# A change to a kernel

A Trainium2 kernel in raw Bass. Each change is traced through the code before it is run; then its result is given, and at the end why.

## The inputs

From the reference program:

~~~python
D_MODEL = 1024
BATCH = 1
SEQ = 256
DEPTH = 2
GRID_W = 64
CTX_LEN = 256
N_MIXERS = 2
N_GDN_LAYERS = (DEPTH + 1) // 2
N_SWA_LAYERS = DEPTH // 2
GDN_HEADS = 8
GDN_DK = D_MODEL // GDN_HEADS
GDN_DV = GDN_DK
GDN_WIDTH = GDN_HEADS * GDN_DK
GDN_CONV = 5
GDN_CHUNK = 64
GDN_IN_WIDTH = 4 * GDN_WIDTH + 4 * GDN_HEADS
SWA_Q_HEADS = 16
SWA_KV_HEADS = 4
SWA_GROUP = SWA_Q_HEADS // SWA_KV_HEADS
SWA_HEAD_DIM = D_MODEL // SWA_Q_HEADS
SWA_Q_WIDTH = SWA_Q_HEADS * SWA_HEAD_DIM
SWA_KV_WIDTH = SWA_KV_HEADS * SWA_HEAD_DIM
WINDOW = 128
ATTN_BLOCK = 128
ROPE_BASE = 10000.0
ROPE_AXIS_DIM = SWA_HEAD_DIM // 2
PEER_HEADS = 8
N_KEYS = 128
N_EXPERTS = N_KEYS * N_KEYS
PEER_TOPK = 16
PEER_D_KEY = 256
PEER_HALF = PEER_D_KEY // 2
PEER_BLOCK = 128
ADA_CHUNKS = 6
RMS_EPS = 1e-6
NEG_INF = -1e30
F32 = jnp.float32
DEPTH_2 = 1
EPS = 1e-6
ROPE_THETA = 10000.0
NEG = -1e30
M_HEADS = 4
M_DQK = 64
M_DV = 128
M_CHUNK = 64
M_CONV = 4
M_QK = M_HEADS * M_DQK
M_V = M_HEADS * M_DV
def setup_inputs(seed=0):
    out = dict(first_inputs(seed))
    for name, value in second_inputs(seed + 1).items():
        if name != "x":
            out[name + "_2"] = value
    return out
def setup_inputs(seed=0):
    import zlib
    import numpy as np
    out = dict(_drawn_inputs(seed))
    spreads = {}
    factors = {'norm1_g': 3.672,
     'gdn_norm_g': 4.63,
     'swa_sinks': 64.0,
     'norm1_w_2': 4.556,
     'm_conv_b_2': 64.0,
     'm_igate_b_2': 64.0,
     'm_out_norm_w_2': 23.82,
     'q_norm_w_2': 8.0,
     'kcmp_norm_w_2': 41.208,
     'kslc_norm_w_2': 22.202,
     'kwin_norm_w_2': 8.0,
     'cmp_k_pe_2': 50.835,
     'cmp_v_pe_2': 36.863,
     'merge_gate_b_2': 22.861,
     'norm2_w_2': 11.156,
     'ffn_conv_b_2': 22.906}
    for name, (base, spread) in spreads.items():
        noise = np.random.default_rng([zlib.crc32(name.encode()), seed]).standard_normal(out[name].shape)
        drawn = base * np.exp(spread * noise) if base else spread * noise
        out[name] = jnp.asarray(drawn.astype(out[name].dtype))
    for name, factor in factors.items():
        out[name] = (out[name] * factor).astype(out[name].dtype)
    return out
~~~

## The kernel

This version passes the check below. Parts that the changes do not touch are left out, as marked.

~~~python
from contextlib import ExitStack
import numpy as np
import concourse.bass as bass
from concourse import mybir
F32 = mybir.dt.float32
F32R = mybir.dt.float32r
U32 = mybir.dt.uint32
BF16 = mybir.dt.bfloat16
ALU = mybir.AluOpType
ACT = mybir.ActivationFunctionType
AX = mybir.AxisListType
MUL, ADD, SUB, MAX = ALU.mult, ALU.add, ALU.subtract, ALU.max
BIG = 1e30
EPS = 1e-6
RING = 3
MORE, DEEP = 3, 73
# ... lines 17 to 23 stand in the diff
        self.value = 0
        self.after = {}
class Op:
    def __init__(self, ins):
        self.ins = ins
    def then_inc(self, signal, event, by=1):
        signal.value += by
        signal.after[event] = signal.value
        if self.ins is not None:
            self.ins.then_inc(signal.handle, by)
class Queue:
# ... lines 35 to 38 left out
    def wait_ge(self, signal, event):
        if not self.real:
            return
        value = signal.after[event]
        if self.past.get(signal, 0) < value:
            self.e.wait_ge(signal.handle, value)
            self.past[signal] = value
    def drain(self):
        return Op(self.e.drain() if self.real else None)
    def dma(self, dst, src):
        return Op(self.e.dma_start(dst, src) if self.real else None)
class Vec(Queue):
    def tt(self, out, a, b, op):
        return Op(self.e.tensor_tensor(out, a, b, op) if self.real else None)
# ... lines 53 to 74 left out
    def dot(self, out, a, b, acc):
        return Op(self.e.tensor_tensor_reduce(out, a, b, 1.0, 0.0, MUL, ADD, acc) if self.real else None)
# ... lines 77 to 79 left out
    def act(self, out, a, func, bias=0.0, scale=1.0, acc=None):
        if not self.real:
            return Op(None)
        if acc is None:
            return Op(self.e.activation(out, a, func, bias=bias, scale=scale))
        return Op(self.e.activation(out, a, func, bias=bias, scale=scale, accum_out=acc))
# ... lines 86 to 88 left out
    def mm(self, out, l, r, start, stop, skip=False):
        return Op(self.e.matmul(out, l, r, start=start, stop=stop, skip_group_check=skip) if self.real else None)
# ... lines 91 to 93 left out
        self.mm(out, l[0], r[0], start, False, skip=skip)
        self.mm(out, l[0], r[1], False, False, skip=skip)
        return self.mm(out, l[1], r[0], False, stop, skip=skip)
# ... lines 97 to 106 left out
    at, out = 0, {}
# ... lines 108 to 123 left out
def plan(d):
# ... lines 125 to 137 left out
    def ada(n, q):
        src = d["ada"][256 * q:256 * q + 256, 512 * n:512 * n + 512]
        out.append((("ada", n, q), src.rearrange("(c p) n -> p c n", p=128), 1024, True))
    for n in range(4):
        for q in range(4):
            ada(n, q)
# ... lines 144 to 152 stand in the diff
        add("u", 128, (l,))
        add("v", 128, (l,))
# ... lines 155 to 168 left out
    return out
class Memory:
# ... lines 171 to 176 stand in the diff
    def alloc(self, stack, name, shape, dt=F32):
        size = 4
        for n in shape[1:]:
            size *= n
        at = self.at
        self.at = (at + size + 31) // 32 * 32
        assert self.at <= self.top, (name, self.at)
# ... lines 184 to 189 stand in the diff
    def alloc_top(self, name, shape):
# ... lines 191 to 196 stand in the diff
    def hbm(self, name, shape):
        if name not in self.scratch:
            self.scratch[name] = self.nc.dram_tensor(name, shape, F32, kind="Internal").ap()
        return self.scratch[name]
class Signals:
    def __init__(self, nc):
        self.nc = nc
        self.made = {}
    def __call__(self, name):
        if name not in self.made:
            self.made[name] = Signal(self.nc.alloc_semaphore(name))
# ... lines 208 to 211 left out
def program(nc, d):
    mem = Memory(nc)
# ... lines 214 to 220 left out
def issue(nc, d, mem, S, bank, real, ctx):
# ... lines 222 to 226 left out
    alloc = mem.alloc
    def pair(st, name, shape):
        return alloc(st, name + "h", shape, F32R), alloc(st, name + "l", shape, F32R)
    def bc(ap, shape):
        return ap.broadcast_to(shape)
    def v4(ps):
        return ps[:, :].rearrange("p (c t) -> p c t", c=4)
# ... lines 234 to 240 left out
    XT = alloc(ctx, "XT", [128, 8, 512])
# ... lines 242 to 244 left out
    mod = alloc(ctx, "mod", [128, 2, 48, 2])
    gsc = alloc(ctx, "gsc", [128, 2, 2, 8, 2])
    eps = alloc(ctx, "eps", [128, 4])
    hi = alloc(ctx, "hi", [128, AHEAD, 1024], F32R)
    lo = alloc(ctx, "lo", [128, AHEAD, 1024], F32R)
    def sm(name):
        a, w = SMALL[name]
        return small[:, a:a + w]
# ... lines 253 to 266 left out
    stream = plan(d)
    at = {t[0]: i for i, t in enumerate(stream)}
    slots = [ring[:, i, :] for i in range(RING)]
    slots += [mem.alloc_top(f"ring{i}", [128, 1024])[:, :] for i in range(MORE)]
    arrived = [S(f"arrived{i}") for i in range(RING + MORE)]
    s_hi, s_lo_dve, s_lo_pool, s_used = S("hi_ready"), S("lo_ready_dve"), S("lo_ready_pool"), S("tile_used")
    def slot(i):
        return i % (RING + MORE) if i < DEEP else i % RING
    before, pair_of, pair_before = {}, {}, {}
    inside, in_pair = {}, {}
    splits, rank = [], {}
    for i, (_, _, _, whole) in enumerate(stream):
        before[i] = inside.get(slot(i))
        inside[slot(i)] = i
        if not whole:
# ... lines 282 to 284 left out
            rank[i] = len(splits)
            splits.append(i)
# ... lines 287 to 293 stand in the diff
            if j is not None:
                if j in release:
                    sp.wait_ge(*release[j])
# ... lines 297 to 300 left out
            dst = slots[slot(i)][:, 0:w]
            if len(src.shape) == 3:
                dst = dst.rearrange("p (a b) -> p a b", a=src.shape[1])
            sp.dma(dst, src).then_inc(arrived[slot(i)], i, 16)
    release = {}
    split = {"hi": 0, "lo": 0}
    def hi_to(i):
        while split["hi"] < min(rank[i] + AHEAD, len(splits)):
            t = splits[split["hi"]]
            if t > i + REACH:
                break
            split["hi"] += 1
            k, w = pair_of[t], stream[t][2]
            act.wait_ge(arrived[slot(t)], t)
            if pair_before[t] is not None:
                act.wait_ge(s_used, pair_before[t])
            act.cp(hi[:, k, 0:w], slots[slot(t)][:, 0:w]).then_inc(s_hi, t)
    def lo_to(i, last=None):
        while split["lo"] < min(rank[i] + AHEAD, len(splits)):
            t = splits[split["lo"]]
            if t > i + REACH or last is not None and t > last:
                break
            split["lo"] += 1
            k, w = pair_of[t], stream[t][2]
            e = dve if lo_signal(t) is s_lo_dve else pool
            e.wait_ge(s_hi, t)
            e.tt(lo[:, k, 0:w], slots[slot(t)][:, 0:w], hi[:, k, 0:w].bitcast(F32), SUB).then_inc(lo_signal(t), t)
# ... lines 328 to 330 left out
    def proj_pe(tiles, h, a, z, ps, free, ready=None, front=1):
# ... lines 332 to 334 left out
        for c in range(8):
            cs = slice(c * 128, (c + 1) * 128)
# ... lines 337 to 344 left out
        for n in range(front, len(tiles)):
            w = tile(tiles[n])
            free(n)
            for c in range(8):
                cs = slice(c * 128, (c + 1) * 128)
# ... lines 350 to 353 left out
    def down_pe(tiles, rhs, banks):
        for n, i in enumerate(tiles):
            w = tile(i)
            r = rhs(n)
            for m in range(8):
                cs = slice(m * 128, (m + 1) * 128)
# ... lines 360 to 362 left out
    def tok_pe(name, n, steps, h, tiles, ps, free):
        c = 0
        for j, w in enumerate(steps):
            i = at[(name, j)]
            x = tile(i)
            if j == 0:
                for tt in tiles:
                    free(tt)
            for q in range(w):
                ws = (x[0][:, q * n:(q + 1) * n], x[1][:, q * n:(q + 1) * n])
                for tt in tiles:
                    ts = slice(tt * 128, (tt + 1) * 128)
# ... lines 375 to 383 stand in the diff
        ready(c)
        if c >= 2:
            act.wait_ge(s_sum, (name, c - 2))
        act.act(n_sq[c % 2][:, 0:z - a], XT[:, c, a:z], ACT.Square).then_inc(s_sq, (name, c))
    def norm_sum(name, c, a, z, b):
        pe.wait_ge(s_sq, (name, c))
        pe.mm(bank[b][:, 0:z - a], ones, n_sq[c % 2][:, 0:z - a], c == 0, c == 7).then_inc(s_sum, (name, c))
# ... lines 391 to 393 left out
    def norm_high(name, h, a, spans):
        for c in range(8):
            act.wait_ge(s_xn, (name, c))
# ... lines 397 to 405 left out
    def norm_apply(name, h, a, z, spans):
        def low(c):
# ... lines 408 to 412 left out
            op.then_inc(s_xn, (name, "low", c))
        for c in range(8):
            if c >= 3:
                dve.wait_ge(s_xn, (name, "low", c - 3))
            for lo_, hi_, scale, shift in spans:
                v = slice(lo_ - a, hi_ - a)
                op = dve.stt(n_xn[c % 3][:, v], XT[:, c, lo_:hi_], scale[:, c:c + 1], n_rs[:, v], MUL, MUL)
            op.then_inc(s_xn, (name, c))
            if c >= 1:
                low(c - 1)
        low(7)
# ... lines 424 to 430 stand in the diff
        pe.wait_ge(arrived[slot(i)], i)
        for j in range(2):
            op = pe.mm(bank[b][:, :], cond[:, 2 * q + j, :], slots[slot(i)][:, 512 * j:512 * j + 512],
                       q == 0 and j == 0, q == 3 and j == 1)
        op.then_inc(s_used, i)
    def ada_evict(n, b):
        act.wait_ge(s_used, at[("ada", n, 3)])
        if n >= 2:
            act.wait_ge(s_col, n - 2)
        act.cp(rows[n % 2][0:2, :], bank[b][0:2, :]).then_inc(s_row, n)
    def ada_turn(n, b, col):
        pe.wait_ge(s_row, n)
        for k in range(4):
            op = pe.mm(bank[b][:, col + 2 * k:col + 2 * k + 2], rows[n % 2][0:2, k * 128:(k + 1) * 128], ident[0:2, 0:2],
                       True, True)
        op.then_inc(s_col, n)
    def ada_bias(m, z, b, tag):
        dve.tt(mod[:, 0, m:z, :], bank[b][:, 0:2 * (z - m)].rearrange("p (n j) -> p n j", j=2),
               bc(sm("adab0")[:, m:z].unsqueeze(2), (128, z - m, 2)), ADD).then_inc(s_mod, tag)
    def ada_scale(l, q, tag, js=(0, 1)):
        dve.wait_ge(s_mod, tag)
        for j in js:
            op = dve.stt(gsc[:, l, q, :, j], mod[:, l, 24 * q + 8:24 * q + 16, j], 1.0, sm(f"n{q + 1}g{l}"), ADD, MUL)
        op.then_inc(s_mod, (l, q))
# ... lines 455 to 495 left out
    def gdn_project(qT, kT, vT, zT, decay, gc):
# ... lines 497 to 500 left out
        g, beta, Gc, nGc, Gl, cd, eG, bG, kd = decay
        with ExitStack() as st:
# ... lines 503 to 507 left out
            abT = inv[0]
            ab = alloc(st, "g_ab", [128, 4, 32])
# ... lines 510 to 515 stand in the diff
            qk = [qT[:, n, :] for n in range(8)] + [kT[:, n, :] for n in range(8)]
            AB, SUM = 4, 3
            ROOT = (12, 20)
            def tensor():
# ... lines 520 to 538 left out
                for n in proj_pe(w_in, h, 0, 512, lambda n: bank[n % 4], free, normed("g1"), 3):
# ... lines 540 to 563 left out
                    if n == ROOT[0]:
                        pe.wait_ge(s_gate, "Gl")
                    for k in range(2):
# ... lines 567 to 580 stand in the diff
                    act.wait_ge(s_conv, n)
                    dst = (qT, kT, vT)[n // 8][:, n % 8, :].rearrange("p (s t) -> p s t", s=2)
                    act.act(dst, acc[n % 2][:, :, :], ACT.Silu).then_inc(s_silu, n)
# ... lines 584 to 587 left out
                    act.act(sq[j % 2][:, :], qk[j], ACT.Square).then_inc(s_sq, j)
                def root(k):
                    act.wait_ge(s_norm, 8 * k + 7)
                    scale, bias = ((128.0, eps[:, 1:2]), (1.0, eps[:, 0:1]))[k]
                    act.act(inv[k][0:8, :], bank[5][0:8, :], ACT.Sqrt, bias=bias[0:8], scale=scale).then_inc(s_sq, ("root", k))
                for n in range(32):
                    hi_to(w_in[n])
                    if n == 1:
                        act.wait_ge(arrived[slot(i_ab)], i_ab)
                        act.cp(wab[0][:, :, :], raw_ab).then_inc(s_wab, 0)
                    if 1 <= n <= 24:
                        silu(n - 1)
                    if 2 <= n <= 17:
                        square(n - 2)
# ... lines 602 to 609 stand in the diff
                        act.act(ea[:, :], sm("alog"), ACT.Exp).then_inc(s_exp, "ea")
                        act.wait_ge(s_gate, "biased")
                        act.act(tx[1][:, :, :], tx[0][:, :, :], ACT.Abs).then_inc(s_exp, "abs")
# ... lines 613 to 616 left out
                    if n == AB + 7:
                        act.wait_ge(s_gate, "kd")
# ... lines 619 to 624 left out
            def vector():
                norm_apply("g1", h, 0, 512, spans)
                cw = sm("convw")
                full = (128, 4, 16)
                def conv(n):
                    p = bank[n % 4][:, :].rearrange("p (s t) -> p s t", s=2)
                    x = acc[n % 2]
                    dve.wait_ge(s_used, w_in[n])
# ... lines 633 to 636 left out
                    for q in (0, 1, 3, 4):
                        o = q - 2
                        to = slice(max(0, -o), 256 - max(0, o))
                        of = slice(max(0, o), 256 + min(0, o))
                        dve.wait_ge(s_conv, (n, before_))
# ... lines 642 to 647 stand in the diff
                def scale(j):
                    dve.wait_ge(s_norm, ("spread", j))
                    dve.tt(qk[j], qk[j], bank[6 + j % 2][:, :], MUL).then_inc(s_inv, j)
                for n in range(32):
                    lo_to(w_in[n])
                    if n == 1:
                        dve.wait_ge(s_wab, 0)
                        dve.tt(wab[1][:, :, :], raw_ab, wab[0][:, :, :].bitcast(F32), SUB).then_inc(s_gate, "wab")
                    if n < 24:
                        conv(n)
# ... lines 658 to 660 left out
                    if n == AB + 1:
# ... lines 662 to 664 left out
                        dve.tt(tx[0][:, :, :], ab[:, :, 0:16], bc(sm("dtb").unsqueeze(1), full), ADD).then_inc(s_gate, "biased")
                    if n == AB + 3:
                        dve.wait_ge(s_exp, "ln")
                        dve.stt(tx[0][:, :, :], tx[0][:, :, :], 0.0, tx[2][:, :, :], MAX, ADD).then_inc(s_gate, "softplus")
                        dve.wait_ge(s_gate, "softplus")
                        dve.stt(g[:, :, :], tx[0][:, :, :], -1.0, bc(ea[:, :].unsqueeze(1), full), MUL, MUL).then_inc(s_gate, "g")
                    if n == AB + 6:
# ... lines 672 to 677 left out
                        dve.tt(kd[:, :, :], Gl[:, :, :], Gc[:, :, :], SUB).then_inc(s_gate, "kd")
                    if n == AB + 8:
                        dve.wait_ge(s_exp, "eG")
                        dve.tt(bG[:, :, :], eG[:, :, :], beta[:, :, :], MUL)
                    for k in range(2):
                        if n == ROOT[k] - 1:
                            inverse(k)
# ... lines 685 to 699 stand in the diff
        g, beta, Gc, nGc, Gl, cd, eG, bG, kd = decay
        s_mm, s_copy, s_vec, s_mask = S("head_mm"), S("head_copied"), S("head_vec"), S("head_masked")
        with ExitStack() as st:
            def gk(name):
                a, w = GDNC[name]
                return gc[:, a:a + w]
# ... lines 706 to 714 stand in the diff
            cs = [slice(c * 128, (c + 1) * 128) for c in range(4)]
            def parts(hd):
# ... lines 717 to 723 stand in the diff
                    pe.tr(ps[0][:, cs[c]], kT[:, hd, cs[c]], ident)
                    op = pe.tr(ps[1][:, cs[c]], vT[:, hd, cs[c]], ident)
                op.then_inc(s_mm, (hd, "kv"))
                yield True
                for b, x in ((2, kT), (3, qT)):
                    for c in range(4):
                        op = pe.mm(ps[b][:, cs[c]], kT[:, hd, cs[c]], x[:, hd, cs[c]], True, True)
                    op.then_inc(s_mm, (hd, "kk" if b == 2 else "qk"))
                    yield True
                for dr in range(2):
                    pe.wait_ge(s_vec, (hd, "kt") if dr == 0 else (hd, "bv"))
# ... lines 735 to 737 left out
                    op.then_inc(s_mm, (hd, "decay", dr))
# ... lines 739 to 749 left out
                for s in range(1, 7):
                    for dr in range(2):
                        pe.wait_ge(s_mask, (hd, s, dr))
                        pe.wait_ge(s_vec, (hd, "XT", s - 1, dr))
                        if s > 1:
                            pe.wait_ge(s_copy, (hd, "X", s - 1, dr))
                        for c in range(4):
                            op = pe.mm(ps[dr][:, cs[c]], (D)[:, dr, c], XT_[:, dr, c], True, True)
                        op.then_inc(s_mm, (hd, "Y", s, dr))
                    yield True
                    for dr in range(2):
                        pe.wait_ge(s_copy, (hd, "Y", s, dr))
                        if s == 1:
                            pe.wait_ge(s_vec, (hd, "aq", 1))
                        for c in range(4):
                            op = pe.mm(ps[2 + dr][:, cs[c]], X[:, dr, c], DT[:, dr, c], True, True)
                        op.then_inc(s_mm, (hd, "XT", s, dr))
                    yield True
                    if s < 6:
                        for dr in range(2):
                            pe.wait_ge(s_vec, (hd, "XT", s, dr))
                            for c in range(4):
                                op = pe.tr(ps[dr][:, cs[c]], XT_[:, dr, c], ident)
# ... lines 773 to 781 stand in the diff
                for n in range(4):
                    for dr in range(2):
# ... lines 784 to 790 stand in the diff
                        op = pe.mm(b[:, 0:128], XT_[:, dr, c], bv[:, dr, c], True, n == 0)
                        if n:
                            op = pe.mm(b[:, 0:128], X[:, dr, c], D[:, :, n - 1][:, dr], False, True)
                        op.then_inc(s_mm, (hd, "vn", n, dr))
                    yield True
                    for dr in range(2):
                        c = order[dr][n]
                        pe.wait_ge(s_copy, (hd, "vn", n, dr))
# ... lines 799 to 805 stand in the diff
                        if n:
                            op = pe.mm(ps[0][:, cs[c]], D[:, :, n - 1][:, dr], qd[:, dr, c], False, False, skip=True)
# ... lines 808 to 814 stand in the diff
                for _ in range(5):
                    yield True
                for dr in range(2):
                    col = dr * 8 + hd
# ... lines 819 to 822 left out
                    op.then_inc(s_copy, (hd, "D", dr))
# ... lines 824 to 832 left out
                for s in range(1, 7):
                    for dr in range(2):
                        act.wait_ge(s_mm, (hd, "Y", s, dr))
                        if s == 1:
                            act.wait_ge(s_vec, (hd, "aq", dr))
                        act.cp(DT[:, dr], v4(ps[dr])).then_inc(s_copy, (hd, "Y", s, dr))
                    yield True
                    yield True
                    if s < 6:
                        for dr in range(2):
                            act.wait_ge(s_mm, (hd, "flip", s, dr))
                            act.cp(X[:, dr], v4(ps[dr])).then_inc(s_copy, (hd, "X", s, dr))
                        yield True
                for dr in range(2):
                    act.wait_ge(s_mm, (hd, "w", dr))
                    act.cp(X[:, dr], v4(ps[2 + dr]), scale=-1.0).then_inc(s_copy, (hd, "w", dr))
                    yield True
                for n in range(4):
                    for dr in range(2):
                        act.wait_ge(s_mm, (hd, "vn", n, dr))
                        act.cp(vn[:, n % 2, dr], ps[1 + dr][:, 0:128]).then_inc(s_copy, (hd, "vn", n, dr))
# ... lines 854 to 860 stand in the diff
                    if hd >= 2:
                        dve.wait_ge(s_mm, (hd - 2, "o", 3, 1))
                    dve.tt(D[:, dr], v4(ps[dr]), bc(gk(m1).unsqueeze(1), full), ADD)
                    dve.tt(DT[:, dr], v4(ps[dr]), bc(gk(m2).unsqueeze(1), full), SUB).then_inc(s_vec, (hd, "DT", dr))
                def strict(dr):
                    col = dr * 8 + hd
                    dve.wait_ge(s_copy, (hd, "D", dr))
                    dve.wait_ge(s_mm, (hd, "kk"))
                    for c in range(4):
                        op = dve.stt(LM[:, dr, c], ps[2][:, cs[c]], beta[:, c, col:col + 1], D[:, dr, c], MUL, MUL)
                    op.then_inc(s_vec, (hd, "LM", dr))
                def queries(dr):
                    dve.wait_ge(s_copy, (hd, "decayed", dr))
                    dve.wait_ge(s_mm, (hd, "qk"))
                    dve.tt(aq[:, dr], v4(ps[3]), DT[:, dr], MUL).then_inc(s_vec, (hd, "aq", dr))
                    dve.wait_ge(s_copy, (hd, "eG", dr))
                    dve.tt(qd[:, dr], qd[:, dr], qT[:, hd, :].rearrange("p (c t) -> p c t", c=4), MUL).then_inc(s_vec, (hd, "qd", dr))
                def first(dr):
# ... lines 879 to 887 left out
                for dr in range(2):
                    col = dr * 8 + hd
# ... lines 890 to 912 left out
                for s in range(1, 7):
                    yield True
                    for dr in range(2):
                        dve.wait_ge(s_mm, (hd, "XT", s, dr))
                        dve.tt(XT_[:, dr], XT_[:, dr], v4(ps[2 + dr]), SUB).then_inc(s_vec, (hd, "XT", s, dr))
# ... lines 918 to 930 stand in the diff
                        for dr in range(2):
                            c = order[dr][n]
                            col = dr * 8 + hd
                            b = ps[3 if dr == 0 else 1]
                            dve.wait_ge(s_mm, (hd, "S", n, dr))
                            if n == 0:
                                op = dve.cp(D[:, :, n][:, dr], b[:, 0:128])
                            else:
                                dve.wait_ge(s_vec, (hd, "S", n - 1, dr))
                                op = dve.stt(D[:, :, n][:, dr], D[:, :, n - 1][:, dr], cd[:, c, col:col + 1],
                                             b[:, 0:128], MUL, ADD)
                            op.then_inc(s_vec, (hd, "S", n, dr))
                    yield True
# ... lines 944 to 954 stand in the diff
                    yield True
                    yield True
# ... lines 957 to 960 left out
                for s in range(2, 7):
                    yield True
                    for dr in range(2):
                        pool.wait_ge(s_mm, (hd, "Y", s - 1, dr))
# ... lines 965 to 982 left out
    def gdn_norms(st, name, srcs, scales, then=None, finish=()):
# ... lines 984 to 1027 left out
    def gdn_out(O, zT):
        s_oh, s_ol, s_add = S("gdn_out_hi"), S("gdn_out_lo"), S("gdn_added")
        first = at[("gdn_out", 0)]
        with ExitStack() as st:
# ... lines 1032 to 1037 left out
            def low(n):
# ... lines 1039 to 1046 left out
            g0, g1 = mods(0, 0, 0)[2], mods(0, 0, 1)[2]
# ... lines 1048 to 1106 left out
    def peer_up(l, nt, name, h, A, G, R, ga, groups):
        s_keys, s_q, s_score, s_top = S("keys_loaded"), S("query_copied"), S("score_sum"), S("routed")
        s_pick, s_exp, s_turn = S("picked"), S("gate_exp"), S("route_turned")
        s_both, s_mm, s_put = S("gate_columns"), S("gates_product"), S("gates_put")
# ... lines 1111 to 1119 left out
        first = scr(8192)
# ... lines 1121 to 1147 left out
        wq = [at[("wq", l, i)] for i in range(16)]
# ... lines 1149 to 1157 left out
        last = max(i for i in behind if behind[i])
        assert sum(len(x) for x in behind.values()) == n_groups
        fetch = min(last + 4, 126)
        def tensor():
# ... lines 1162 to 1185 left out
            for i in range(128):
# ... lines 1187 to 1192 left out
                for c in range(8):
                    cs = slice(c * 128, (c + 1) * 128)
# ... lines 1195 to 1354 left out
        def low():
# ... lines 1356 to 1363 left out
    def peer_down(l, nt, name, Ag, Gg, av, halves, groups, then, late):
        s_act, s_res = S("expert_act"), S("expert_added")
        after, b_sum = then
# ... lines 1367 to 1373 left out
        def tensor():
            for i in range(128):
# ... lines 1376 to 1378 left out
                for m in range(8):
                    if i == 0 and 4 <= m // per:
                        pe.wait_ge(S("expert_gelu"), (name, 120 + m // per))
                    cs = slice(m * 128, (m + 1) * 128)
# ... lines 1383 to 1431 left out
    def ada_late(st):
        s_load = [S(f"late_loaded{i}") for i in range(4)]
        s_row, s_silu, s_dot = S("late_cond_loaded"), S("late_cond"), S("late_dot")
        row = alloc(st, "late_row", [128, 2, 1024])
        tiles = [alloc(st, f"late_w{i}", [128, 1024]) for i in range(4)]
        rest = [alloc(st, f"late_out{i}", [128, 512])[:, :].bitcast(BF16) for i in range(2)]
        dots = alloc(st, "late_dots", [128, 80])
# ... lines 1439 to 1443 left out
        def load(i):
            if i == 0:
                act.dma(row[:, :, :], d["crow"]).then_inc(s_row, 0, 16)
            if i == 4:
                act.wait_ge(s_row, 0)
                act.act(row[:, :, :], row[:, :, :], ACT.Silu).then_inc(s_silu, 0)
            if i % 2 == 0 and i < 112:
# ... lines 1451 to 1457 stand in the diff
                if k == 0:
                    dve.wait_ge(s_silu, 0)
                dve.wait_ge(s_load[k % 4], k)
                for j, col in enumerate(used[k]):
                    if col >= 2:
                        dve.wait_ge(s_dot, col - 2)
                    dve.dot(rest[col % 2], tiles[k % 4][:, :], row[:, j, :], dots[:, col:col + 1]).then_inc(s_dot, col)
            if i == 118:
                dve.wait_ge(s_dot, 79)
                dve.tt(mod[:, 0, 40:48, :], dots[:, 0:16].rearrange("p (m j) -> p m j", j=2),
                       bc(sm("adab0")[:, 40:48].unsqueeze(2), (128, 8, 2)), ADD)
                dve.tt(mod[:, 1, 0:16, :], dots[:, 16:48].rearrange("p (m j) -> p m j", j=2),
                       bc(sm("adab1")[:, 0:16].unsqueeze(2), (128, 16, 2)), ADD)
                dve.tt(mod[:, 1, 16:48, 0], dots[:, 48:80], sm("adab1")[:, 16:48], ADD).then_inc(s_mod, "late")
                ada_scale(1, 0, "late")
                ada_scale(1, 1, "late", (0,))
        return load, dot
    def swa():
        s_load, s_raw, s_rot, s_sin = S("swa_constants"), S("swa_copied"), S("swa_rotated"), S("swa_swapped")
        s_qk, s_vec, s_exp, s_add = S("swa_mm"), S("swa_vec"), S("swa_act"), S("swa_added")
        first = at[("swa_in", 0)]
        out = at[("swa_out", 0)]
        W = 5
# ... lines 1481 to 1680 left out
    def hybrid():
        with ExitStack() as st:
            c_ = alloc(st, "b_c", [128, NNSAC])
            s_load = S("nsa_constants")
# ... lines 1685 to 1720 left out
    def hybrid_project(st, h, t, bk):
        s_out, s_conv, s_silu = S("hybrid_copied"), S("hybrid_conv"), S("hybrid_silu")
        s_sq, s_mm, s_vec = S("heads_square"), S("heads_mm"), S("heads_vec")
# ... lines 1724 to 1735 left out
        cs, ec = t["cs"], t["ec"]
        s_load = S("nsa_constants")
        four = (128, 2, 4)
        tiles = [at[("w_in2", n)] for n in HYBRID_FIRST]
# ... lines 1740 to 1963 left out
    def attend(st, h, t, bk, hmp, on):
        s_mem = S("memory_vec")
        s_qk, s_vec, s_act = S("attend_mm"), S("attend_vec"), S("attend_act")
        s_out, s_gates = S("gates_copied"), S("sparse_act")
        mqk, mv, vsw, hm, mo, cs, ec = (t[n] for n in ("mqk", "mv", "vsw", "hm", "mo", "cs", "ec"))
        nq, ks, kw, kcm, vcm, gates = (t[n] for n in ("nq", "ks", "kw", "kcm", "vcm", "gates"))
        W = 6
# ... lines 1971 to 2021 left out
        def memory_dve(hd):
            u = hd
            z = mst[:, hd]
            D, s = sc[u % W][:, 0:384], sc[u % W][:, 384:768]
# ... lines 2026 to 2073 left out
        def memory_act(hd):
            u = hd
            z = mst[:, hd]
            D, out = sc[u % W][:, 0:384], bank[6 + u % 2]
# ... lines 2078 to 2233 left out
    def merge(t, hmp, on):
        s_y, s_yh, s_add = S("merged"), S("merged_hi"), S("merge_added")
        s_vec, s_act = S("attend_vec"), S("attend_act")
        gm = t["gm"]
        with ExitStack() as st:
# ... lines 2239 to 2244 left out
            def tensor():
# ... lines 2246 to 2249 left out
                def row(n):
# ... lines 2251 to 2272 left out
            def vector():
# ... lines 2274 to 2279 left out
                def low(m):
# ... lines 2281 to 2297 left out
    def mlp():
# ... lines 2299 to 2302 left out
        with ExitStack() as st:
# ... lines 2304 to 2351 left out
            def vector():
# ... lines 2353 to 2359 left out
                def low(n):
# ... lines 2361 to 2400 left out
def constants():
# ... lines 2402 to 2404 left out
    cst = {"ident": np.eye(128), "ones": np.ones((128, 128)), "bones": (part // 64 == free // 64) * 1.0,
           "iota": np.tile(i, (128, 1)) * 1.0, "hot": np.tile(np.arange(15) == 7, (128, 1)) * 1.0}
# ... lines 2407 to 2447 left out
def layout(x):
# ... lines 2449 to 2485 left out
    pick2 = np.concatenate([np.concatenate([nh[c], nh[4 + c]]) for c in range(4)])
    fm = np.concatenate([w2[:, 0:512], w2[:, 1024:1536], w2[:, 1544:2056][:, pick2], w2[:, 2056:2184],
                         w2[:, 2184:2312], w2[:, 2312:2440], w2[:, 2568:2696], w2[:, 2848:4896]], 1)
    tok = np.concatenate([w2[:, 2440:2568], w2[:, 2696:2824], w2[:, 1536:1544], w2[:, 2824:2848]], 1)
    cst, gd, swc, nsc = constants()
    def w1(w):
# ... lines 2492 to 2499 stand in the diff
        "keys": a["peer_sub_keys"].reshape(2, 16, 128, 128).transpose(0, 3, 1, 2).reshape(2, 128, 2048),
        "u": a["peer_u"].reshape(2, 128, 128, 8, 128).transpose(0, 1, 4, 3, 2).reshape(2, 128, 128, 1024),
        "v": a["peer_v"].reshape(2, 128, 128, 1024),
        "swa_in": up(np.concatenate([sw[:, pick], sw[:, 1024:1280]], 1)), "swa_v": sw[:, 1280:1536],
# ... lines 2504 to 2523 left out
~~~

## The check

Each version is built for the chip and then run in the instruction-level simulator with its race detector on. The run must end, and the outputs must be finite and agree with the reference within bounds. A version can fail by a data race, a semaphore race, a deadlock, NaN or inf, wrong values, a read of memory that it has not written, or a refusal by the build. The simulator fills memory that was never written with NaN and refuses most reads of bytes that still belong to an earlier tile.

## Change 1, to the kernel above

~~~diff
--- before.py
+++ after.py
@@ -17,7 +17,7 @@
 AHEAD = 3
 REACH = 4
 HYBRID_FIRST = (12, 13, 8, 9, 10, 11, 14, 15, 0, 1, 2, 3)
-ADA_BEHIND = ((), (0,), (1,), (2, 3))
+ADA_BEHIND = range(4, 28)
 class Signal:
     def __init__(self, handle):
         self.handle = handle
@@ -144,9 +144,9 @@
     out.append((("gdn_ab",), d["gdn_ab"].rearrange("(c p) n -> p c n", p=128), 256, True))
     for n in range(32):
         add("gdn_in", 32, order=[n])
-        if 4 <= n < 28:
-            for q in ADA_BEHIND[n % 4]:
-                ada(4 + (n - 4) // 4, q)
+        if n in ADA_BEHIND:
+            k = n - ADA_BEHIND[0]
+            out.append((("adat", k), d["adat"][k], 1024, True))
     add("gdn_out", 8)
     def peer(l):
         add("wq", 16, (l,))
@@ -171,6 +171,7 @@
     def __init__(self, nc):
         self.nc = nc
         self.scratch = {}
+        self.offset = {}
         self.free_top()
         self.at = (nc.sbuf_base + 63) // 64 * 64
         self.made = {}
@@ -184,6 +185,7 @@
         stack.callback(self.back, at)
         if name not in self.made:
             self.made[name] = self.nc.alloc_sbuf_tensor_at(name, list(shape), dt, offset=at)
+            self.offset[name] = at
         return self.made[name]
     def back(self, at):
         self.at = at
@@ -191,6 +193,10 @@
         self.top -= 4 * shape[1]
         if name not in self.made:
             self.made[name] = self.nc.alloc_sbuf_tensor_at(name, list(shape), F32, offset=self.top)
+        return self.made[name]
+    def over(self, name, shape, first):
+        if name not in self.made:
+            self.made[name] = self.nc.alloc_sbuf_tensor_at(name, list(shape), F32, offset=self.offset[first])
         return self.made[name]
     def free_top(self):
         self.top = self.nc.sbuf_usable_end // 64 * 64
@@ -287,7 +293,7 @@
     def whole(i):
         return stream[i][3]
     def lo_signal(i):
-        return s_lo_pool if stream[i][0][0] in ("wq", "u") else s_lo_dve
+        return s_lo_pool if stream[i][0][0] in ("gdn_in", "wq", "u") else s_lo_dve
     def sync():
         for i, (_, src, w, _) in enumerate(stream):
             j = before[i]
@@ -375,9 +381,11 @@
                     op = pe.mm3(ps(tt)[:, 0:n], (h[0][:, c + q, ts], h[1][:, c + q, ts]), ws, c + q == 0, c + q == 7)
             op.then_inc(s_used, i)
             c += w
-    n_sq = [alloc(ctx, f"n_sq{i}", [128, 512]) for i in range(2)]
+    n_sq2 = alloc(ctx, "n_sq", [128, 1024])
+    n_sq = [n_sq2[:, 512 * i:512 * i + 512] for i in range(2)]
     n_rs = alloc(ctx, "n_rs", [128, 512])
-    n_xn = [alloc(ctx, f"n_xn{i}", [128, 512]) for i in range(3)]
+    n_xn3 = alloc(ctx, "n_xn", [128, 1536])
+    n_xn = [n_xn3[:, 512 * i:512 * i + 512] for i in range(3)]
     s_sq, s_sum, s_rs = S("norm_square"), S("norm_sum"), S("norm_scale")
     s_xn, s_hh = S("norm_scaled"), S("norm_hi")
     def norm_square(name, c, a, z, ready):
@@ -424,7 +432,8 @@
     def normed(name):
         return lambda c: pe.wait_ge(s_xn, (name, "low", c))
     s_cond, s_row, s_col, s_mod = S("cond_ready"), S("ada_row"), S("ada_column"), S("ada_params")
-    cond = mem.alloc_top("cond", [128, 1024])[:, :].rearrange("p (c j) -> p c j", c=8)
+    cond_ = mem.alloc_top("cond", [128, 1024])
+    cond = cond_[:, :].rearrange("p (c j) -> p c j", c=8)
     rows = n_xn[0:2]
     def ada_pe(n, q, b):
         i = at[("ada", n, q)]
@@ -510,6 +519,10 @@
             wab = pair(st, "g_wab", [128, 8, 32])
             tx = [alloc(st, f"g_t{i}", [128, 4, 16]) for i in range(3)]
             ea = alloc(st, "g_ea", [128, 16])
+            dots = alloc(st, "g_dots", [128, 48])
+            row = (n_sq2[:, :], n_xn3[:, 0:1024])
+            rest = [cond_[:, 512 * j:512 * j + 512].bitcast(BF16) for j in range(2)]
+            s_row2, s_rows, s_dot = S("cond_rows_loaded"), S("cond_rows"), S("ada_dot")
             w_in = [at[("gdn_in", n)] for n in range(32)]
             i_ab = at[("gdn_ab",)]
             raw_ab = slots[slot(i_ab)][:, 0:256].rearrange("p (c n) -> p c n", n=32)
@@ -567,14 +580,6 @@
                         if n - ROOT[k] in range(4):
                             spread(8 * k + 2 * (n - ROOT[k]))
                             spread(8 * k + 2 * (n - ROOT[k]) + 1)
-                    m = 4 + (n - 4) // 4
-                    if 4 <= n < 28:
-                        for q in ADA_BEHIND[n % 4]:
-                            if q == 0 and m > 4:
-                                pe.wait_ge(s_mod, ("block", m - 1))
-                            ada_pe(m, q, 4)
-                    if 8 <= n <= 28 and n % 4 == 0:
-                        ada_turn(m - 1, 4, 0)
             def scalar():
                 norm_high("g1", h, 0, spans)
                 def silu(n):
@@ -602,8 +607,15 @@
                     if n >= 24:
                         act.wait_ge(s_used, w_in[n])
                         act.act(zT[:, n - 24, :], bank[n % 4][:, :], ACT.Silu).then_inc(s_silu, ("z", n))
-                    if 8 <= n <= 28 and n % 4 == 0:
-                        ada_evict(3 + (n - 4) // 4, 4)
+                    if n == 1:
+                        act.wait_ge(s_xn, ("g1", "low", 7))
+                        for j in range(2):
+                            act.dma(row[j], d["crow"][:, j, :]).then_inc(s_row2, j, 16)
+                    if n == 3:
+                        act.wait_ge(s_row2, 1)
+                        for j in range(2):
+                            op = act.act(row[j], row[j], ACT.Silu)
+                        op.then_inc(s_rows, 0)
                     if n == AB + 2:
                         act.wait_ge(s_gate, "ab")
                         act.act(beta[:, :, :], ab[:, :, 16:32], ACT.Sigmoid).then_inc(s_exp, "beta")
@@ -642,6 +654,15 @@
                         dve.stt(x[:, :, to], p[:, :, of], cw[:, 5 * n + q:5 * n + q + 1], x[:, :, to], MUL,
                                 ADD).then_inc(s_conv, (n, q) if q < 4 else n)
                         before_ = q
+                def dot(k):
+                    i = at[("adat", k)]
+                    dve.wait_ge(s_rows, 0)
+                    dve.wait_ge(arrived[slot(i)], i)
+                    for j in range(2):
+                        if k:
+                            dve.wait_ge(s_dot, (k - 1, j))
+                        col = 2 * k + j
+                        dve.dot(rest[j], slots[slot(i)], row[j], dots[:, col:col + 1]).then_inc(s_dot, (k, j))
                 def inverse(k):
                     dve.wait_ge(s_sq, ("root", k))
                     dve.rcp(inv[k][0:8, :], inv[k][0:8, :]).then_inc(s_inv, ("inverse", k))
@@ -685,15 +706,18 @@
                         if n - ROOT[k] in range(4):
                             scale(8 * k + 2 * (n - ROOT[k]))
                             scale(8 * k + 2 * (n - ROOT[k]) + 1)
-                    if 8 <= n <= 28 and n % 4 == 0:
-                        m = 3 + (n - 4) // 4
-                        dve.wait_ge(s_col, m)
-                        ada_bias(4 * m, 4 * m + 4, 4, ("block", m))
-                ada_scale(0, 1, ("block", 9))
+                    if n - 1 in ADA_BEHIND:
+                        dot(n - 1 - ADA_BEHIND[0])
+                dve.wait_ge(s_dot, (23, 1))
+                dve.tt(mod[:, 0, 16:40, :], dots[:, :].rearrange("p (n j) -> p n j", j=2),
+                       bc(sm("adab0")[:, 16:40].unsqueeze(2), (128, 24, 2)), ADD).then_inc(s_mod, "dots")
+                ada_scale(0, 1, "dots")
             tensor()
             scalar()
             vector()
             release[i_ab] = (s_gate, "wab")
+            for k in range(24):
+                release[at[("adat", k)]] = (s_dot, (k, 1))
             meet("gdn_in")
     def gdn_heads(qT, kT, vT, decay, gc):
         O = vT
@@ -706,9 +730,11 @@
             for e in (dve, pool):
                 e.wait_ge(S("gdn_constants"), 0)
             sets = []
+            kdec = mem.over("g_kd", [128, 4, 2, 4, 128], "hi")
             for w in range(2):
                 B = [alloc(st, f"g_b{w}{i}", [128, 2, 4, 128]) for i in range(8)]
-                sets.append((B, v4(n_sq[w]), n_xn[w][:, :].rearrange("p (n d t) -> p n d t", n=2, d=2)))
+                B += [kdec[:, 2 * w], kdec[:, 2 * w + 1]]
+                sets.append((B, n_sq[w].rearrange("p (c t) -> p c t", c=4), n_xn[w].rearrange("p (n d t) -> p n d t", n=2, d=2)))
             full = (128, 4, 128)
             order = ((2, 3, 0, 1), (3, 2, 1, 0))
             tri = ("triF", "triB")
@@ -717,7 +743,7 @@
                 B, kt, vn = sets[hd % 2]
                 return (*B, kt, vn, bank[4 * (hd % 2):4 * (hd % 2) + 4])
             def tensor(hd):
-                D, DT, LM, X, XT_, bv, aq, qd, kt, vn, ps = parts(hd)
+                D, DT, LM, X, XT_, bv, aq, qd, kb, kl, kt, vn, ps = parts(hd)
                 if hd >= 2:
                     pe.wait_ge(s_vec, (hd - 2, "out"))
                 for c in range(4):
@@ -773,9 +799,10 @@
                             op.then_inc(s_mm, (hd, "flip", s, dr))
                         yield True
                 for dr in range(2):
-                    pe.wait_ge(s_vec, (hd, "kbg", dr))
+                    pe.wait_ge(s_mask, (hd, "kb", dr))
+                    pe.wait_ge(s_vec, (hd, "XT", 6, dr))
                     for c in range(4):
-                        op = pe.mm(ps[2 + dr][:, cs[c]], LM[:, dr, c], XT_[:, dr, c], True, True)
+                        op = pe.mm(ps[2 + dr][:, cs[c]], kb[:, dr, c], XT_[:, dr, c], True, True)
                     op.then_inc(s_mm, (hd, "w", dr))
                     yield True
                 first = True
@@ -784,7 +811,7 @@
                         c = order[dr][n]
                         if n == 0:
                             pe.wait_ge(s_copy, (hd, "w", dr))
-                            pe.wait_ge(s_vec, (hd, "kd", 1))
+                            pe.wait_ge(s_mask, (hd, "kl", 1))
                         else:
                             pe.wait_ge(s_vec, (hd, "S", n - 1, 1))
                         b = ps[1 + dr]
@@ -799,7 +826,7 @@
                         if n < 3:
                             if dr == 1:
                                 pe.wait_ge(s_copy, (hd, "vn", n, 0))
-                            pe.mm(ps[3 if dr == 0 else 1][:, 0:128], DT[:, dr, c], vn[:, n % 2, dr], True,
+                            pe.mm(ps[3 if dr == 0 else 1][:, 0:128], kl[:, dr, c], vn[:, n % 2, dr], True,
                                   True).then_inc(s_mm, (hd, "S", n, dr))
                         op = pe.mm(ps[0][:, cs[c]], vn[:, n % 2, dr], aq[:, dr, c], first, False, skip=True)
                         first = False
@@ -808,7 +835,7 @@
                         op.then_inc(s_mm, (hd, "o", n, dr))
                     yield True
             def scalar(hd):
-                D, DT, LM, X, XT_, bv, aq, qd, kt, vn, ps = parts(hd)
+                D, DT, LM, X, XT_, bv, aq, qd, kb, kl, kt, vn, ps = parts(hd)
                 def eg(dr):
                     act.wait_ge(s_vec, (hd, "DT", dr))
                     act.act(qd[:, dr], v4(ps[dr]), ACT.Exp).then_inc(s_copy, (hd, "eG", dr))
@@ -854,7 +881,7 @@
                     yield True
                     yield True
             def vector(hd):
-                D, DT, LM, X, XT_, bv, aq, qd, kt, vn, ps = parts(hd)
+                D, DT, LM, X, XT_, bv, aq, qd, kb, kl, kt, vn, ps = parts(hd)
                 def decays(dr):
                     dve.wait_ge(s_mm, (hd, "decay", dr))
                     m1, m2 = ("U", "L") if dr == 0 else ("L", "U")
@@ -918,13 +945,8 @@
                     yield True
                     if s < 6:
                         yield True
-                for dr in range(2):
-                    col = dr * 8 + hd
-                    dve.wait_ge(s_vec, (hd, "XT", 6, 1))
-                    dve.wait_ge(s_mask, (hd, 6, 1))
-                    dve.tt(LM[:, dr], kt[:, :, :], bc(bG[:, :, col:col + 1], full), MUL).then_inc(s_vec, (hd, "kbg", dr))
-                    dve.tt(DT[:, dr], kt[:, :, :], bc(kd[:, :, col:col + 1], full), MUL).then_inc(s_vec, (hd, "kd", dr))
-                    yield True
+                yield True
+                yield True
                 for n in range(4):
                     yield True
                     if n < 3:
@@ -944,11 +966,19 @@
                 dve.wait_ge(s_mm, (hd, "o", 3, 1))
                 dve.cp(O[:, hd, :], ps[0][:, :]).then_inc(s_vec, (hd, "out"))
             def masks(hd):
-                D, DT, LM, X, XT_, bv, aq, qd, kt, vn, ps = parts(hd)
+                D, DT, LM, X, XT_, bv, aq, qd, kb, kl, kt, vn, ps = parts(hd)
                 def level(s, dr):
                     pool.tt(D[:, dr], LM[:, dr], bc(gk(f"m{dr}{s}").unsqueeze(1), full), MUL).then_inc(s_mask, (hd, s, dr))
-                for _ in range(7):
-                    yield True
+                for _ in range(3):
+                    yield True
+                pool.wait_ge(s_vec, (hd, "kt"))
+                if hd >= 2:
+                    pool.wait_ge(s_mm, (hd - 2, "o", 3, 1))
+                for x, decays, name in ((kb, bG, "kb"), (kl, kd, "kl")):
+                    for dr in range(2):
+                        col = dr * 8 + hd
+                        pool.tt(x[:, dr], kt[:, :, :], bc(decays[:, :, col:col + 1], full), MUL).then_inc(s_mask, (hd, name, dr))
+                        yield True
                 for dr in range(2):
                     pool.wait_ge(s_vec, (hd, "LM", dr))
                     level(0, dr)
@@ -1451,7 +1481,7 @@
                 k = i // 2
                 if k >= 4:
                     act.wait_ge(s_dot, used[k - 4][-1])
-                act.dma(tiles[k % 4][:, :], d["adat"][k]).then_inc(s_load[k % 4], k, 16)
+                act.dma(tiles[k % 4][:, :], d["adat"][24 + k]).then_inc(s_load[k % 4], k, 16)
         def dot(i):
             if i % 2 == 0 and 6 <= i < 118:
                 k = (i - 6) // 2
@@ -2492,8 +2522,8 @@
         return w.reshape(4, 4, 128, 256).transpose(0, 2, 1, 3).reshape(4, 128, 1024)
     out = {
         "small": small, "cst": cst, "gdnc": gd, "swac": swc, "nsac": nsc, "xT": xt,
-        "ada": a["ada_w"][0][:, 0:5120],
-        "adat": np.concatenate([a["ada_w"][0].T[5120:6144], a["ada_w"][1].T]).reshape(56, 128, 1024),
+        "ada": a["ada_w"][0][:, 0:2048],
+        "adat": np.concatenate([a["ada_w"][0].T[2048:6144], a["ada_w"][1].T]).reshape(80, 128, 1024),
         "crow": np.broadcast_to(np.stack([a["c"][0], a["c_ctx"]])[None], (128, 2, 1024)),
         "gdn_in": up(win[:, 0:4096]), "gdn_ab": win[:, 4096:4128], "gdn_out": up(a["gdn_w_out"][0]),
         "wq": np.stack([up(a["peer_w_query"][l]) for l in range(2)]),
~~~

### Trace

1. Hunks in order.
 - `ADA_BEHIND = range(4, 28)`; `plan` emits one `("adat", k)` tile after each `gdn_in` n in 4..27.
 - `Memory.offset` and `Memory.over`: a second SBUF tensor at the offset of an existing one.
 - `lo_signal`: `gdn_in` low halves move to Pool, on `s_lo_pool`.
 - `n_sq`, `n_xn` become slices of `n_sq2` [128,1024] and `n_xn3` [128,1536]. `cond_` keeps the unshaped handle.
 - `gdn_project`: new `g_dots` [128,48], `row`, `rest`, and signals `cond_rows_loaded`, `cond_rows`, `ada_dot`. PE, ACT and DVE ada blocks on bank 4 are removed; `dot(k)` and a `mod[:, 0, 16:40]` write are added; `adat` tiles enter `release`.
 - `gdn_heads`: `kdec = mem.over("g_kd", [128, 4, 2, 4, 128], "hi")` gives `kb` and `kl`. DVE products into `LM` and `DT` become Pool products, signalled on `s_mask`.
 - `ada_late` reads `adat[24 + k]`; `layout` widens `adat` to 80 tiles and narrows `ada` to 2048 columns.

2. Stream count. 16 ada, 1 ab, 32 gdn_in and 24 adat make 73, equal to `DEEP`. For n from 4 to 28, `gdn_in` n is tile 13+2n and `adat` k is 22+2k. `gdn_in` 31 is tile 72, and `gdn_out` 0 and 1 are tiles 73 and 74. The old stream also had 24 extra tiles, so the slot switch stays in place.

3. Layout. Columns 2048..5119 of `ada_w[0]` are 24 tiles, matching `mod` columns 16..39. `ada_late` starts at tile 24, column 5120, which is `mod` column 40; its last tile is 24+55 = 79. Both agree. The four retained ada blocks need columns 0..2047, which the narrowed `ada` has.

4. Could the tile ring deadlock? ACT at n=11 runs `hi_to(w_in[11])`, tile 35, and splits as far as tile 39. SP must first load tile 38 (adat 8), whose slot held tile 32 (adat 5), released by `(s_dot, (5, 1))`. DVE issues `dot(5)` at n=10, where the printed waits need ACT iterations no later than 10. At n=5, `dot(0)` needs `s_rows`, incremented by ACT at n=3. No cycle appears in the printed lines.

5. Are `row` and `rest` free? ACT loads `row` after `act.wait_ge(s_xn, ("g1", "low", 7))`, so DVE has reached the final low part, and the norm squares were summed before `n_rs` existed. Earlier use of `rows` fed the modulation that this norm uses. `cond` is read by `ada_pe` for blocks 0..3, whose result also precedes the norm. `rest[j]` is 1024 BF16 over 512 floats, fitting the dot shape, and `dve.wait_ge(s_dot, (k - 1, j))` orders its rewrites. The definition of `sq` is left out, so nothing is claimed about it. The final bias waits for `(23, 1)`, and `ada_scale` waits for `"dots"`.

6. Pool low halves. `e.wait_ge(s_hi, t)` follows ACT's wait for `s_used` of the previous pair holder, so Pool does not overwrite a pair that PE still reads. SBUF operands are legal for GpSimd, and the Trainium skill's page "GPSIMD Engine Reference" assigns fixed partitions to each core, so an elementwise subtraction crosses none.

7. Pool products in heads. `kb` and `kl` wait for `(hd, "kt")`, and for `(hd - 2, "o", 3, 1)` before reuse of the set. PE waits for `(hd, "kb", dr)` and `(hd, "kl", 1)`; since Pool increments in issue order with one counter, the latter value covers `kl` 0. Three yields plus four equal the old seven. `kt` is not rewritten for hd+2 before PE passes `(hd, "out")`, which lies after the `kl` wait. The heads themselves are consistent.

8. What bytes does `kdec` take? 4·2·4·128 = 4096 floats, 16384 bytes per partition, starting at `hi`. `hi` is 3·1024·4 = 12288 bytes, and `lo` is allocated next at a 32-byte multiple. Thus `g_kd` covers all of `hi[:, 0..2]` and `lo[:, 0]`. Two sets of 8192 bytes are both used, by even and odd heads.

9. Is anything live in `hi` during the heads? In `gdn_project`, `scalar` runs `hi_to(w_in[n])` for every n to 31, without a limit. The loop is `while split["hi"] < min(rank[i] + AHEAD, len(splits))`. The non-whole tiles before 73 are exactly the 32 `gdn_in` tiles, so `rank[72]` = 31 and the bound is 34. Split entries 32 and 33 are the `gdn_out` tiles 73 and 74, provided those tiles are non-whole as `add` makes `gdn_in`. The break `t > i + REACH` tests 73 and 74 against 76 and does not stop it.

10. Can these copies run? Tile 73 uses slot 1, last held by tile 67; tile 74 uses slot 2, last held by tile 68 = adat 23, released by `dot(23)` at DVE n=28. Both arrive. ACT then executes `act.cp(hi[:, k, 0:w], ...)`, and `lo_to(w_in[31])` writes their low halves. So two weight tiles for `gdn_out` sit in the pair buffers when `meet("gdn_in")` is passed.

11. Does anything rebuild them? `split["hi"]` only increments, so a later `hi_to(first)` starts beyond both tiles. The exact `pair_of` line is left out, but every possible k lies inside the overwritten `hi`; if k is rank modulo 3, tile 73 has k=2 and tile 74 has k=0, the latter losing its low half too. Pool then writes `kb` and `kl` for heads 0..7 over them.

12. Which symptom? The pair writes precede `meet("gdn_in")`; Pool writes follow `(hd, "kt")`. PE consumes `kb` and `kl` by waits before its own queue reaches `gdn_out`, so the bad read is ordered after the Pool writes. The bytes are initialised and finite: key vectors times decays. PE multiplies `gdn_out` weights 0 and 1 with those numbers in the high part. Two of eight output weight tiles are replaced, far beyond rounding error. The body of `meet` is left out; if it did not cover Pool, a race would be a lesser possibility.

13. Space: `g_dots` adds 192 bytes, `kdec` adds none, and the merged buffers have the same sizes, so no real growth arises.

14. Weighing: stream, modulation and heads close. The decisive fault is the overlay on `hi` and part of `lo` while two pre-split `gdn_out` tiles are waiting there; it is met on every schedule. The expected outcome is finite but wrong output. A memory-ownership refusal at the same read is the main alternative.

Verdict before the run: it gives wrong values (chance of passing: 12 in 100).

### Result

The version read memory that it had not written, or went out of bounds.

~~~text
RuntimeError: Attempt to read data for sbuf tensor hi_56 (id: 13) accessed memory that's potentially conflicting with
  - g_kd_87 (line 199, 
~~~

## Trying a fix

Steps 9 to 11 found this fault: `hi_56` in the message is the pair buffer `hi` holding pre-split `gdn_out` tiles, and `g_kd_87` is `kdec`. The message is cut after line 199. Both splitters must stop at `gdn_in` 31 and resume after the heads.

~~~diff
--- before.py
+++ after.py
@@ -311,8 +311,8 @@
     release = {}
     split = {"hi": 0, "lo": 0}
-    def hi_to(i):
+    def hi_to(i, last=None):
         while split["hi"] < min(rank[i] + AHEAD, len(splits)):
             t = splits[split["hi"]]
-            if t > i + REACH:
+            if t > i + REACH or last is not None and t > last:
                 break
             split["hi"] += 1
@@ -597,5 +597,5 @@
                     act.act(inv[k][0:8, :], bank[5][0:8, :], ACT.Sqrt, bias=bias[0:8], scale=scale).then_inc(s_sq, ("root", k))
                 for n in range(32):
-                    hi_to(w_in[n])
+                    hi_to(w_in[n], w_in[31])
                     if n == 1:
                         act.wait_ge(arrived[slot(i_ab)], i_ab)
@@ -671,5 +671,5 @@
                     dve.tt(qk[j], qk[j], bank[6 + j % 2][:, :], MUL).then_inc(s_inv, j)
                 for n in range(32):
-                    lo_to(w_in[n])
+                    lo_to(w_in[n], w_in[31])
                     if n == 1:
                         dve.wait_ge(s_wab, 0)
@@ -1059,4 +1059,6 @@
         s_oh, s_ol, s_add = S("gdn_out_hi"), S("gdn_out_lo"), S("gdn_added")
         first = at[("gdn_out", 0)]
+        hi_to(first - 1)
+        lo_to(first - 1)
         with ExitStack() as st:
             OP = pair(st, "h_o", [128, 8, 512])
~~~

Tiles 73 and 74 are now split in `gdn_out`, so `hi` and `lo` are rewritten after the overlay's last use. ACT's wait for `(7, "vn", 3, 1)` follows PE's last reads of `kb` and `kl`; the low halves wait for `s_hi`. No space is added. Remaining risks are a left-out splitter call during the heads, or a later hidden fault such as a race over `row`; neither outweighs the direct cure. Chance of passing: 80 in 100.

The patched version passed the check.

The run confirms that stopping both splitters at `gdn_in` 31, together with the two added calls, cures the fault in the check; the patched version was not run on a chip. The cut message names no instruction, so that the refused read is PE's read of a `gdn_out` tile is taken from the code. That `gdn_out` is issued after the heads, and where it reads these pairs, stands in lines left out. It gives up splitting two `gdn_out` tiles ahead and keeps the overlay. This run does not show that the added calls at `first - 1` are needed. "Both splitters must stop" is too strong: `g_kd` at a free address would also do, if 16384 bytes remain.

## Why change 1 failed

The deciding rule is the check's own: it "refuses most reads of bytes that still belong to an earlier tile". Before the change, these decay products went into `LM` and `DT`, so no printed line of the heads wrote into the pair buffers. A chip, not run, would be harmed too: by the code's order, the weights are replaced with key products before PE reads them.

The trace in hindsight. Steps 8 to 11 reached the real cause with correct sizes. The wrong turn is the forecast in step 14, which puts wrong output first and the refusal only as "the main alternative". It rests on step 12's sentence "The bytes are initialised and finite", which is true; initialised was taken to mean readable. `over` calls `alloc_sbuf_tensor_at` with its own name, so `g_kd` is a separate tensor, unlike the `n_sq` slices of a single one. The run therefore stops at the read, before any output is compared.

A smaller slip: step 9 follows only the last call, bound 34. Tile 73 is already split at n = 30, where `rank[71]` is 30, the bound is 33 and 73 does not exceed 75. The conclusion is unaffected.

To carry over. When a new tensor is laid over a prefetch buffer, find the last tile that the prefetch loop fills before the overlay is written, and check that nothing prefetched into the overlaid bytes is read afterwards without being written again first. If something is, and it is read under the old tensor's name, forecast this simulator's ownership refusal, which meets most such reads though not all, before wrong values.
